# A change to a kernel

A Trainium2 kernel in raw Bass. Each change is traced through the code before it is run; then its result is given, and at the end why.

## The inputs

From the reference program:

~~~python
D_MODEL = 1024
BATCH = 1
SEQ = 512
DEPTH = 2
DEEPNORM_ALPHA = (2 * DEPTH) ** 0.25
DEEPNORM_BETA = (8 * DEPTH) ** -0.25
LN_EPS = 1e-5
CONV_CH = D_MODEL
CONV_WIDTH = 31
SSM_INNER = D_MODEL
SSM_HEAD_DIM = 64
SSM_HEADS = SSM_INNER // SSM_HEAD_DIM
SSM_GROUPS = 2
SSM_HPG = SSM_HEADS // SSM_GROUPS
SSM_STATE = 128
SSM_CONV = 4
SSM_CHUNK = 128
SSM_XBC = SSM_INNER + 2 * SSM_GROUPS * SSM_STATE
EVEN_IN = 2 * CONV_CH + SSM_INNER + SSM_XBC + SSM_HEADS
EVEN_MIX = CONV_CH + SSM_INNER
GLA_HEADS = 4
GLA_DK_TOTAL = D_MODEL // 2
GLA_DV_TOTAL = D_MODEL
GLA_DK = GLA_DK_TOTAL // GLA_HEADS
GLA_DV = GLA_DV_TOTAL // GLA_HEADS
GLA_RANK = 16
GLA_TAU = 16.0
GLA_CHUNK = 64
ODD_IN = 2 * GLA_DK_TOTAL + 2 * GLA_DV_TOTAL + GLA_RANK
MEM_LEN = 256
XA_HEADS = 4
XA_HEAD_DIM = D_MODEL // XA_HEADS
D_FF = 4 * D_MODEL
N_EVEN = (DEPTH + 1) // 2
N_ODD = DEPTH // 2
DEPTH_2 = 1
HEAD_DIM = 64
BLOCK = 128
RMS_EPS = 1e-6
SUBLN_EPS = 1e-5
A_HEADS = 4
B_HEADS = 8
B_KV_HEADS = 2
def setup_inputs(seed=0):
    out = dict(first_inputs(seed))
    for name, value in second_inputs(seed + 1).items():
        if name != "x":
            out[name + "_2"] = value
    return out
def setup_inputs(seed=0):
    import zlib
    import numpy as np
    out = dict(_drawn_inputs(seed))
    spreads = {}
    factors = {'even_conv_b': 8.0,
     'even_conv_ln_g': 8.0,
     'even_conv_ln_b': 8.0,
     'even_ssm_conv_b': 8.0,
     'even_d_skip': 8.0,
     'even_ssm_norm_g': 8.0,
     'odd_b_gate': 5.228,
     'odd_head_norm_g': 8.0,
     'b_forget_2': 8.0,
     'lambda_q1_2': 8.0,
     'lambda_k1_2': 6.87,
     'lambda_q2_2': 5.862,
     'lambda_k2_2': 4.373,
     'subln_gain_2': 4.721,
     'sinks_2': 6.835}
    for name, (base, spread) in spreads.items():
        noise = np.random.default_rng([zlib.crc32(name.encode()), seed]).standard_normal(out[name].shape)
        drawn = base * np.exp(spread * noise) if base else spread * noise
        out[name] = __import__('jax').numpy.asarray(drawn.astype(out[name].dtype))
    for name, factor in factors.items():
        out[name] = (out[name] * factor).astype(out[name].dtype)
    return out
~~~

## The kernel

This version passes the check below. Parts that the changes do not touch are left out, as marked.

~~~python
from contextlib import ExitStack
import concourse.bass as bass
from concourse import mybir
F32 = mybir.dt.float32
F32R = mybir.dt.float32r
ALU = mybir.AluOpType
ACT = mybir.ActivationFunctionType
AX = mybir.AxisListType
P = 128
T = 512
TT = T // P
D = 1024
KC = D // P
PANEL = 256
# ... lines 15 to 22 left out
XBC = 1536
XC = XBC // P
MEM = 256
XH = 4
GH = 4
GV = 256
RAW_SLOTS = 2
W_SLOTS = 4
FM, TM, TM_MEM, FM_MEM, UP = "fm", "tm", "tm_mem", "fm_mem", "up"
RMA, RMB = "rows_a", "rows_b"
def weight_plan():
    plan = []
# ... lines 35 to 47 stand in the diff
    rows("even_out_conv", "even_w_out", 0)
    def attention(i):
        add(f"xq{i}", f"xa_w_q{i}", 0, range(0, D, PANEL), FM)
        rows(f"xo{i}", f"xa_w_o{i}", 0)
    def mlp(i):
        for q in range(4):
            add(f"mlp{i}", f"mlp_w1{i}", 0, range(q * D, (q + 1) * D, PANEL), FM)
            rows(f"mlp{i}", f"mlp_w2{i}", q * D)
    add("xk1a", "xa_w_k1", 0, [0, PANEL], FM_MEM)
    attention(0)
    add("xk1b", "xa_w_k1", 0, [2 * PANEL, 3 * PANEL], FM_MEM)
    mlp(0)
    add("xv1a", "xa_w_v1", 0, [0, PANEL], TM_MEM)
    add("gla_qk", "odd_w_in", 0, range(0, D, PANEL), FM)
    for hd in range(GH):
        add("gla_v", "odd_w_in", 0, [D + GV * hd], TM)
        add("gla_g", "odd_w_in", 0, [2 * D + GV * hd], TM)
    rows("odd_out", "odd_w_out", 0)
    add("xv1b", "xa_w_v1", 0, [2 * PANEL, 3 * PANEL], TM_MEM)
    attention(1)
    mlp(1)
    base = dict(a=0, b=2048, c=3328, gm=5384)
    for n, b in enumerate("abc"):
# ... lines 71 to 82 stand in the diff
    rows("w_o", "w_o_2", 0)
    return plan
PLAN = weight_plan()
NPANEL = len(PLAN)
FIRST_PANEL = {}
for _n, _p in enumerate(PLAN):
    FIRST_PANEL.setdefault(_p[0], _n)
CHUNKS = {FM: 2, TM: 2, FM_MEM: 2, TM_MEM: 1, UP: 4, "kv": 2, RMA: 0, RMB: 4}
CONV_STEPS = KC // 2 * (CONV_W - 1)
PE_TAPS = 16
CHUNK0, _c = [], 0
for _n, _p in enumerate(PLAN):
# ... lines 95 to 103 left out
def stage_chunk(name):
    return CHUNK0[FIRST_PANEL[name]]
# ... lines 106 to 185 left out
def build(nc, w, out):
    with ExitStack() as ctx:
# ... lines 188 to 193 left out
        raw = sb("raw", [P, RAW_SLOTS, KC, PANEL])
# ... lines 195 to 199 left out
        x_hi = sb("x_hi", [P, KC, T], F32R)
        x_lo = sb("x_lo", [P, KC, T], F32R)
# ... lines 202 to 228 left out
        psum = [ctx.enter_context(nc.psum_tensor(f"gemm{i}", [P, 512], F32)) for i in range(GEMM_BANKS)]
# ... lines 230 to 247 left out
        names = ("par_loaded x_loaded small_loaded rows_loaded spilled reloaded mem_loaded lam_loaded out_sent "
                 "a_ready ws_ready gained out_rstd rms_rstd final_loaded first_half out_first out_second dt_abs dt_soft dta_ready seg_ready dte_ready decay_ready skip_ready m_ready xdt_ready xw_ready state_ready "
                 "conv_sum xbc_conv xbc_ready gated ssm_rstd y_gated sq_ready sum_in ln_var ln_rstd ln_xn "
                 "conv_first diag_ready tap_done xbc_first mem_spilled memo_loaded k_out v_out kv_loaded h_ready ln_hi hid_relu unit_max unit_exp p_ready log_ready b_ready eb_ready qkt_ready  "
# ... lines 252 to 290 left out
        Z = h
# ... lines 292 to 319 left out
        YT = area(12288, TT, T)
# ... lines 321 to 343 left out
        def wait_chunk(eng, c):
            eng.wait_ge(chunk_done, c + 1)
            return psum[c % GEMM_BANKS]
# ... lines 347 to 353 left out
        def free_chunk(ins, c):
            ins.then_inc(chunk_free[c % GEMM_BANKS], 1)
# ... lines 356 to 358 left out
        def _(sp):
            def load(n):
                stage, name, row, col, kind = PLAN[n]
# ... lines 362 to 364 left out
                if kind == UP:
                    src = w[name][0:512, col:col + 512].rearrange("(k p) n -> p k n", p=P)
                    for half in range(2):
                        sp.dma_start(raw[:, s, 4 * half:4 * half + 4, :],
                                     src[:, :, half * PANEL:(half + 1) * PANEL]).then_inc(raw_loaded[s], 16)
                    return
                if name == "w_in_2q":
                    a = (col - 2048) // PANEL
                    src = w["w_in_2"][0:D, 2048:2560].rearrange("(k p) (g j d) -> p k j g d", p=P, g=2, d=64)
# ... lines 374 to 384 left out
                if kind in (RMA, RMB):
                    src = w[name][row:row + 512, col:col + 512].rearrange("(k p) n -> p k n", p=P)
# ... lines 387 to 389 left out
                src = w[name][row:row + D, col:col + PANEL].rearrange("(k p) n -> p k n", p=P)
# ... lines 391 to 401 left out
        def _(pool):
# ... lines 403 to 412 left out
            step(pool.affine_select(out=ident[:, :], in_=ident[:, :], compare_op=ALU.not_equal, fill=1.0, base=0,
                                    pattern=[[-1, P]], channel_multiplier=1))
            step(pool.affine_select(out=triu[:, :], in_=triu[:, :], compare_op=ALU.is_ge, fill=0.0, base=0,
# ... lines 416 to 448 left out
            step(pool.iota(R, [[1, T]], base=-384, channel_multiplier=-1, allow_small_or_imprecise_dtypes=True))
            step(pool.affine_select(out=R, in_=R, compare_op=ALU.is_ge, fill=NEG, base=384,
                                    pattern=[[-1, T]], channel_multiplier=1))
            step(pool.tensor_copy(RB, R[:, 256:512]))
            step(pool.affine_select(out=RB[:, 0:P], in_=RB[:, 0:P], compare_op=ALU.is_ge, fill=NEG, base=-1,
# ... lines 454 to 458 left out
        def _(pe):
# ... lines 460 to 479 left out
            def gemm(stage, hi, lo, ready=None, panels=None, wide=None):
                n0 = at["panel"]
                n1 = n0 + panels if panels else n0 + sum(1 for p in PLAN if p[0] == stage)
# ... lines 483 to 502 left out
                for n in range(n0 + 2 if wide else n0, n1):
# ... lines 504 to 515 left out
                    elif kind in (TM, TM_MEM):
                        w_ready(2 * n + 2)
                        a = 2 * n % W_SLOTS
                        for t2 in range(2 if kind == TM else 1):
                            dst = next_chunk()
                            for t in range(2):
                                tok = slice((2 * t2 + t) * P, (2 * t2 + t + 1) * P)
                                for k in range(KC):
                                    operand(k)
                                    ins = product3(dst[:, t * PANEL:(t + 1) * PANEL], hi[:, k, tok], lo[:, k, tok],
# ... lines 526 to 555 left out
            def gemm_rows(stage, hi, lo, ready=None, halves=2, normed=False, between=None, late=False):
                n0 = at["panel"]
                seen = [0]
                def operand(k):
                    if ready is not None and k >= seen[0]:
                        ready(k)
                        seen[0] = k + 1
                def product(dst, t, s, kk, k):
                    cols, tok = slice(512 * kk, 512 * kk + 512), slice(t * P, (t + 1) * P)
                    return product3(dst[:, :], hi[:, k, tok], lo[:, k, tok], piece(w_hi, s)[:, cols],
                                    piece(w_lo, s)[:, cols], k == 0, k == KC - 1)
                for half in range(halves):
                    n = n0 + 2 * half
                    assert PLAN[n][0] == stage and PLAN[n][4] == RMA
                    dst = [None] * TT
                    whole = 2 if normed and half == 1 else 3
                    for j in range(whole):
                        w_ready(2 * n + j + 1)
                        for t in range(TT):
                            if j == 0:
                                dst[t] = next_chunk()
                            for kk in range(2):
                                if t == TT - 1 or not late:
                                    operand(2 * j + kk)
                                ins = product(dst[t], t, 2 * n + j, kk, 2 * j + kk)
                        ins.then_inc(pieces_used, 1)
                        if between is not None and j == 0:
                            between()
                    w_ready(2 * n + 4)
                    for t in range(TT):
                        for j in range(whole, 4):
                            for kk in range(2):
                                if t == TT - 1 or not late:
                                    operand(2 * j + kk)
                                ins = product(dst[t], t, 2 * n + j, kk, 2 * j + kk)
                            if j == 2 and t == TT - 1:
                                ins.then_inc(pieces_used, 1)
                        ins.then_inc(chunk_done, 1)
                at["panel"] = n0 + 2 * halves
# ... lines 595 to 640 left out
            def filled_norm(name, src, stage, loads):
                pe.wait_ge(S["memo_loaded"], 16 * loads)
                gemm(stage, MEMO_HI, MEMO_LO, panels=1)
                turn_rows(name, src)
                gemm(stage, MEMO_HI, MEMO_LO, panels=1)
# ... lines 646 to 652 left out
            gemm("conv_in", x_hi, x_lo, panels=1, ready=lambda k: aux_read(pe, "x", k))
# ... lines 654 to 656 left out
            gemm("conv_in", x_hi, x_lo, panels=1)
            def small_rows(key, n, heads):
                pe.wait_ge(S["ws_ready"], n + 1)
                dst = next_aux(key)
                for k in range(KC):
                    ins = product3(dst[0:heads, :], ws_hi[:, k, 0:heads], ws_lo[:, k, 0:heads], x_hi[:, k, :],
                                   x_lo[:, k, :], k == 0, k == KC - 1)
                ins.then_inc(aux_done, 1)
            small_rows("dt_rows", 0, SH)
            gemm("conv_in", x_hi, x_lo, panels=1)
# ... lines 667 to 683 left out
            def memory_steps(count):
                for _ in range(count):
# ... lines 686 to 691 left out
                    for k in range(KC):
# ... lines 693 to 695 left out
                        else:
                            tok = slice(half * P, half * P + P)
                            ins = product3(at["dst"][:, half * PANEL:(half + 1) * PANEL], MEM_HI[:, k, tok],
# ... lines 699 to 703 left out
            def tile_operands(c):
                tok = slice(SSM_W - 1 + c * P, SSM_W - 1 + (c + 1) * P)
                sums_as_rows(c)
                if c == 0:
                    pe.wait_ge(S["xbc_ready"], XC)
                dst = next_aux("cb", c)
                for g in range(2):
                    ins = pe.matmul(dst[:, g * P:(g + 1) * P], XB[:, 8 + g, tok], XB[:, 10 + g, tok],
                                    start=True, stop=True)
                ins.then_inc(aux_done, 1)
                for half in range(2):
                    dst = next_aux("xs", c, half)
                    for j in range(4):
                        ins = turn(dst[:, j * P:(j + 1) * P], XB[:, 4 * half + j, tok])
                    ins.then_inc(aux_done, 1)
                dst = next_aux("bt", c)
                for g in range(2):
                    ins = turn(dst[:, g * P:(g + 1) * P], XB[:, 8 + g, tok])
                ins.then_inc(aux_done, 1)
            def first_taps():
                chunk_read(pe, stage_chunk("conv_in") + 2 * (KC - 1))
                dst = next_chunk()
                for i in range(PE_TAPS):
                    pe.wait_ge(S["diag_ready"], i + 1)
                    ins = pe.matmul(dst[:, :], DIAG[:, i % 3, :], U[:, KC - 1, i:i + T], start=(i == 0),
                                    stop=(i == PE_TAPS - 1))
                    ins.then_inc(chunk_done if i == PE_TAPS - 1 else S["tap_done"], 1)
            gemm("conv_in", x_hi, x_lo, panels=3)
            turned_memory()
            gemm("conv_in", x_hi, x_lo, panels=2)
# ... lines 734 to 742 stand in the diff
            for c in range(TT):
                tok = slice(SSM_W - 1 + c * P, SSM_W - 1 + (c + 1) * P)
                pe.wait_ge(S["m_ready"], c + 1)
                pe.wait_ge(S["xdt_ready"], c + 1)
                if c:
                    pe.wait_ge(S["state_ready"], c)
                for g in range(2):
                    dst = next_aux("yd", c, g)
                    for j in range(8):
                        ins = pe.matmul(dst[:, 64 * j:64 * j + 64], M[:, 8 * g + j, :], XDT[:, 8 * g + j, :],
                                        start=True, stop=True)
# ... lines 754 to 758 left out
                if c + 1 < TT:
# ... lines 760 to 766 left out
                    tile_operands(c + 1)
# ... lines 768 to 779 left out
            gemm_rows("even_out_ssm", x_hi, x_lo, ready=lambda k: aux_read(pe, "yt", TT - 1, k // 4), halves=1, late=True)
            gemm_rows("even_out_ssm", x_hi, x_lo, halves=1)
            layer_sums("conv", 0)
            gemm_rows("even_out_conv", y_hi, y_lo, normed=True, **y_fill("conv"))
            def cross_attention(i):
                filled_norm(f"m{i}", h, ("xk1a", "xv1b")[i], (1, 3)[i])
                gemm(f"xq{i}", x_hi, x_lo, wide="chunks", **row_fill(f"m{i}", h))
# ... lines 787 to 816 left out
                gemm_rows(f"xo{i}", x_hi, x_lo, ready=lambda k: aux_read(pe, "xpv", i, k), normed=True)
# ... lines 818 to 821 left out
            def mlp(i):
                for q in range(4):
                    gemm(f"mlp{i}", x_hi, x_lo, panels=4, wide=(("chunks", "columns")[i] if q == 0 else None), **(row_fill(f"a{i}", h) if q == 0 else {}))
                    gemm_rows(f"mlp{i}", y_hi, y_lo, normed=(q == 3), **y_fill(f"hid{i}{q}"))
# ... lines 826 to 828 left out
            gemm("gla_qk", x_hi, x_lo, wide="chunks", **row_fill("f0", h))
# ... lines 830 to 846 left out
            def value_gate_products(hd, upto):
                while hd < GH and at["gate"] < upto:
# ... lines 849 to 856 left out
                    ins = product3(at["dst"][:, t * GV:(t + 1) * GV], x_hi[:, k, tok], x_lo[:, k, tok],
# ... lines 858 to 861 left out
            def tile_products(hd, t):
# ... lines 863 to 865 left out
                if t == 0:
                    aux_read(pe, "kend", hd)
                    chunk_read(pe, stage_chunk("gla_v") + 4 * hd + 1)
# ... lines 869 to 886 left out
            gemm("gla_v", x_hi, x_lo, panels=1)
            gemm("gla_g", x_hi, x_lo, panels=1)
# ... lines 889 to 907 left out
            gemm_rows("odd_out", y_hi, y_lo, ready=lambda k: aux_read(pe, "gt", k // 2, k % 2), normed=True)
            cross_attention(1)
            mlp(1)
            def gate_products(b, upto):
                while at["gate"] < upto:
# ... lines 913 to 917 left out
                    ins = product3(at["dst"][:, :], w_hi[:, s % W_SLOTS, k, :], w_lo[:, s % W_SLOTS, k, :],
                                   x_hi[:, k, :], x_lo[:, k, :], k == 0, k == KC - 1)
# ... lines 920 to 940 left out
                    aux_read(pe, name, "T", u, 0)
                    values(u, next_aux(name, "PV", u)).then_inc(aux_done, 1)
                gate_products(b, KC * KC)
                at["gate"] = 0
                at["panel"] += 4
            def turned_output(name, b, n):
                pe.wait_ge(S["y_tm_ready"], n + 1)
                for j in range(4):
                    dst = next_aux(name, j)
                    for t in range(TT):
                        ins = turn(dst[:, t * P:(t + 1) * P], YT[:, t, j * P:(j + 1) * P])
                    ins.then_inc(aux_done, 1)
# ... lines 953 to 960 stand in the diff
                for m in range(2):
                    a = 64 * m
                    pe.matmul(next_aux("A", "S", u, m)[:, 0:(t + 1) * P], QK[a:a + 64, hd, t * P:(t + 1) * P],
                              QK[a:a + 64, 4 + hd, 0:(t + 1) * P], start=True, stop=True).then_inc(aux_done, 1)
            def turns_a(u, dst):
                e = UNIT[("A", u)] % 2
                for kt in range(u[1] + 1):
                    ins = turn(dst[:, kt * P:(kt + 1) * P], EX[:, e, 0, kt * P:(kt + 1) * P])
                return ins
            def values_a(u, dst):
                hd, t = u
                e = UNIT[("A", u)] % 2
                for kt in range(t + 1):
                    ins = pe.matmul(dst[:, 0:P], PT[:, e, kt * P:(kt + 1) * P], BV[:, kt, hd * P:(hd + 1) * P],
                                    start=(kt == 0), stop=(kt == t))
                return ins
            units("a", [(hd, t) for hd in range(4) for t in range(TT)], scores_a, turns_a, values_a)
# ... lines 978 to 984 stand in the diff
                for g in range(2):
                    a = 64 * g
                    lo_key = max(t - 1, 0) * P
                    off = P if t == 0 else 0
                    pe.matmul(next_aux("B", "S", u, g)[:, off:256], QK[a:a + 64, j, t * P:(t + 1) * P],
                              QK[a:a + 64, 4, lo_key:(t + 1) * P], start=True, stop=True).then_inc(aux_done, 1)
            def turns_b(u, dst):
                row = unit_row("b", u)
                for g in range(2):
                    for kk in range(1 if u[1] == 0 else 0, 2):
                        s = slice(g * 256 + kk * P, g * 256 + (kk + 1) * P)
                        ins = turn(dst[:, s], row[:, s])
                return ins
            def values_b(u, dst):
                j, t = u
                e = UNIT[("B", u)] % 2
                for g in range(2):
                    for kk in range(1 if t == 0 else 0, 2):
                        s = slice(g * 256 + kk * P, g * 256 + (kk + 1) * P)
                        ins = pe.matmul(dst[:, g * 64:(g + 1) * 64], PT[:, e, s],
                                        BV[:, t - 1 + kk, g * 64:(g + 1) * 64],
                                        start=(kk == (1 if t == 0 else 0)), stop=(kk == 1))
                return ins
            units("b", [(hd, t) for hd in range(4) for t in range(TT)], scores_b, turns_b, values_b)
# ... lines 1009 to 1021 stand in the diff
            for t in range(TT):
                for s in range(t + 1):
                    ins = pe.matmul(dst[:, 8 * t:8 * t + 8], (triu if s == t else ones)[:, :], sm[:, s, 0:8],
                                    start=(s == 0), stop=(s == t))
            ins.then_inc(aux_done, 1)
            def scores_c(u):
                hd, t = u
                a = 64 * (hd % 2)
                pe.matmul(next_aux("C", "S", u, 0)[:, 0:(t + 1) * P], QK[a:a + 64, hd // 2, t * P:(t + 1) * P],
                          QK[a:a + 64, 4 + hd // 2, 0:(t + 1) * P], start=True, stop=True).then_inc(aux_done, 1)
            def turns_c(u, dst):
                row = unit_row("c", u)
                for kt in range(u[1] + 1):
                    ins = turn(dst[:, kt * P:(kt + 1) * P], row[:, kt * P:(kt + 1) * P])
# ... lines 1036 to 1056 left out
            gemm_rows("w_o", x_hi, x_lo,
# ... lines 1058 to 1060 left out
        def _(act):
# ... lines 1062 to 1088 left out
            def split_to(panel):
                while at["split"] < min(2 * panel + 2, 2 * NPANEL):
                    split_chunk()
            def split_more():
                split_to(at["split"] // 2)
            def split_chunks(upto):
                while at["split"] < min(upto, 2 * NPANEL):
                    split_chunk()
            def rows_split(stage, base=0, half=0, normed=False):
                split_chunks(2 * (FIRST_PANEL[stage] + base + 2 * half) + (6 if normed and half else 7))
# ... lines 1099 to 1105 left out
            def conv_squares(f):
                act.wait_ge(S["conv_sum"], f + 1)
                square(CONV_SQ, f, U[:, f, CONV_W - 1:])
# ... lines 1109 to 1137 left out
            def load_gain(name):
                n = ROW_NORMS.index(name)
                for i, weight in enumerate(("ln_g", "ln_b")):
                    act.dma_start(GAIN[name][:, i, :],
                                  w[weight][n // 3][n % 3].unsqueeze(0).broadcast_to([P, D])).then_inc(gain_loaded, 16)
# ... lines 1143 to 1171 left out
            def stage_keys(stage, half):
                c = stage_chunk(stage) + 2 * half
                if stage == "xk1b" and half == 0:
                    act.wait_ge(S["k_out"], 32)
                for s in range(2):
                    bank = wait_chunk(act, c + s)
                    free_chunk(act.activation(STAGE[:, (2 * half + s) * MEM:(2 * half + s + 1) * MEM], bank[:, 0:MEM],
                                              ACT.Copy), c + s)
                if half:
                    for n in range(4):
                        chunk_read(act, stage_chunk(stage) + n)
                    act.dma_start(k_spill[1][:, 0:D] if stage == "xk1a" else k_spill[1][:, D:2 * D], STAGE)\
                       .then_inc(S["k_out"], 16)
            def stage_values(half):
                c = stage_chunk("xv1a") + half
# ... lines 1187 to 1189 left out
                free_chunk(act.activation(STAGE[:, T * half:T * half + T], bank[:, :], ACT.Copy), c)
# ... lines 1191 to 1194 left out
            def last_values(half):
                c = stage_chunk("xv1b") + half
                bank = wait_chunk(act, c)
                free_chunk(act.activation(VM[:, :, 512 + half * PANEL:512 + (half + 1) * PANEL],
                                          bank[:, :].rearrange("p (t n) -> p t n", t=2), ACT.Copy), c)
            def load_values(i, panels):
                cols = slice(0, panels * PANEL)
                for t in range(2):
                    act.dma_start(VM[:, t, cols].rearrange("p (n c) -> p n c", c=PANEL),
                                  v_spill[i][:, 0:panels * 2 * PANEL].rearrange("p (n t c) -> p t n c", t=2, c=PANEL)[:, t])\
# ... lines 1205 to 1222 left out
            act.dma_start(w_small[:, :, :], w["even_w_in"][:, 4608:4624].rearrange("(k p) n -> p k n", p=P))\
# ... lines 1224 to 1237 left out
            def conv_first(f):
                if f == KC - 1:
                    bank = wait_chunk(act, CONV_CHUNK)
                    act.wait_ge(S["conv_sum"], f - 3)
                    free_chunk(act.activation(CV[:, f % 4, :], bank[:, :], ACT.Identity,
                                              bias=par_col("even_conv_b", f)), CONV_CHUNK)
                    return
                chunk_read(act, stage_chunk("conv_in") + 2 * f)
                if f >= 4:
                    act.wait_ge(S["conv_sum"], f - 3)
                act.activation(CV[:, f % 4, :], U[:, f, 0:T], ACT.Identity, scale=par_col("even_conv_w", f),
                               bias=par_col("even_conv_b", f)).then_inc(S["conv_first"], 1)
            aux_read(act, "par", 3)
            for f in range(KC):
                split_to(FIRST_PANEL["conv_in"] + f + 2)
                c = stage_chunk("conv_in") + 2 * f + 1
                bank = wait_chunk(act, c)
                if f >= 2:
                    chunk_read(act, stage_chunk("conv_in") + 2 * (f - 2))
                free_chunk(act.activation(SG[:, f % 2, :], bank[:, :], ACT.Sigmoid), c)
# ... lines 1258 to 1260 left out
                if f < 4:
                    conv_first(f)
# ... lines 1263 to 1273 left out
            def xbc_silu(j):
                act.wait_ge(S["xbc_conv"], j + 1)
                act.activation(XB[:, j, SSM_W - 1:], TMP[:, j % 2, :], ACT.Silu).then_inc(S["xbc_ready"], 1)
            for j in range(XC):
                if j % 2 == 0:
                    split_to(FIRST_PANEL["xbc"] + j // 2 + 1)
                c = stage_chunk("xbc") + j
                bank = wait_chunk(act, c)
                free_chunk(act.activation(XB[:, j, SSM_W - 1:], bank[:, :], ACT.Copy), c)
                chunk_read(act, c)
                if j >= 2:
                    act.wait_ge(S["xbc_ready"], j - 1)
                act.activation(TMP[:, j % 2, :], XB[:, j, 0:T], ACT.Identity, scale=par_col("even_ssm_conv_w", j),
                               bias=par_col("even_ssm_conv_b", j)).then_inc(S["xbc_first"], 1)
                if j:
                    xbc_silu(j - 1)
                if j in (6, 8):
                    conv_first(j - 2 if j == 6 else 5)
            xbc_silu(XC - 1)
# ... lines 1293 to 1310 stand in the diff
                free_chunk(act.activation(x_plain[:, 0, k, 256:512], bank[:, 0:MEM], ACT.Copy), c)
                if k == KC - 1:
                    for n in range(KC):
                        chunk_read(act, stage_chunk("xk0") + n)
                    act.dma_start(k_spill[0].rearrange("p (a b) -> p a b", b=MEM),
                                  x_plain[:, 0, :, 256:512]).then_inc(S["k_out"], 16)
            def memory_values(n):
                c = stage_chunk("xv0") + n
                bank = wait_chunk(act, c)
                if n:
                    free_chunk(act.activation(VM[:, :, n * PANEL:(n + 1) * PANEL],
                                              bank[:, :].rearrange("p (t n) -> p t n", t=2), ACT.Copy), c)
                    return
                dst = x_plain[:, 1, 0:4, 384:512]
                free_chunk(act.activation(dst, bank[:, :].rearrange("p (a b) -> p a b", b=P), ACT.Copy), c)
# ... lines 1326 to 1349 left out
            def turned_tile(c):
                tok = slice(c * P, (c + 1) * P)
                for g in range(2):
                    bank = wait_aux(act, ("yt", c, g))
                    for j in range(4):
                        ins = act.activation(x_hi[:, 4 * g + j, tok], bank[:, j * P:(j + 1) * P], ACT.Identity,
                                             scale=par_col("even_ssm_norm_g", 4 * g + j))
                    ins.then_inc(x_hi_done, 1)
            def memory_rows(c, part):
                if c < 2:
                    for k in (4 * c + 2 * part, 4 * c + 2 * part + 1):
                        memory_keys(k)
# ... lines 1362 to 1371 stand in the diff
            split_to(FIRST_PANEL["xk0"] + 1)
            for c in range(TT):
                r = 8 + 4 * (c % 2)
                if c:
                    if c == 3:
                        act.wait_ge(S["k_out"], 16)
                    turned_tile(c - 1)
                if c + 1 < TT:
                    act.wait_ge(S["xdt_ready"], c + 1)
                    for hd in range(SH):
                        ins = act.activation(XW[:, hd, :], XDT[:, hd, :], ACT.Copy, scale=sm[:, r + 1, hd:hd + 1])
                    ins.then_inc(S["xw_ready"], 1)
                if c:
                    memory_rows(c - 1, 1)
                if c < 2:
                    conv_squares(2 + c)
                if c == 3:
                    conv_squares(4)
                    conv_squares(5)
# ... lines 1391 to 1412 left out
            rows_split("even_out_ssm")
            split_chunk()
            for f in (6, 7):
                conv_squares(f)
            act.wait_ge(S["mem_spilled"], 16)
            normalised(lambda k: U[:, k, CONV_W - 1:], lambda k: par_col("even_conv_ln_g", k),
                       lambda k: par_col("even_conv_ln_b", k), ACT.Silu,
# ... lines 1420 to 1422 left out
            rows_split("even_out_ssm", half=1)
            for half in range(2):
                rows_split("even_out_conv", half=half, normed=True)
# ... lines 1426 to 1432 left out
            def cross_attention(i):
                name = f"x{i}"
                for n in range(4):
                    split_to(FIRST_PANEL[f"xq{i}"] + n + 1)
                    for s in range(2):
                        c = stage_chunk(f"xq{i}") + 2 * n + s
                        bank = wait_chunk(act, c)
                        free_chunk(act.activation(XQ[:, 2 * n + s, :], bank[:, :], ACT.Copy, scale=1.0 / 16), c)
# ... lines 1441 to 1464 left out
                for half in range(2):
                    rows_split(f"xo{i}", half=half, normed=True)
# ... lines 1467 to 1470 left out
            def mlp(i):
                st = f"mlp{i}"
                for q in range(4):
                    for k in range(KC):
# ... lines 1475 to 1481 left out
                        free_chunk(act.activation(area(0, 2, T)[:, k % 2, :], bank[:, :], ACT.Relu), c)
# ... lines 1483 to 1485 left out
                    for half in range(2):
                        rows_split(st, 8 * q + 4, half, q == 3)
# ... lines 1488 to 1498 left out
            for j in range(KC):
                if j % 2 == 0:
                    split_to(FIRST_PANEL["gla_qk"] + j // 2 + 1)
                c = stage_chunk("gla_qk") + j
                bank = wait_chunk(act, c)
                free_chunk(act.activation((GQ if j < 4 else GK)[:, j % 4, :], bank[:, :], ACT.Copy,
# ... lines 1505 to 1526 left out
            def panel_rows(hd, i):
                c = stage_chunk("gla_v") + 4 * hd + i
# ... lines 1529 to 1531 left out
                free_chunk(act.activation((GVV, GVV, GG, GG)[i][:, hd % 2, 2 * (i % 2):2 * (i % 2) + 2, :],
                                          bank[:, :].rearrange("p (t n) -> p t n", t=2),
                                          ACT.Copy if i < 2 else ACT.Silu), c)
# ... lines 1535 to 1588 left out
            for half in range(2):
                rows_split("odd_out", half=half, normed=True)
# ... lines 1591 to 1593 left out
            act.dma_start(w_small[:, :, 0:8], w["w_in_2"][:, 4864:4872].rearrange("(k p) n -> p k n", p=P))\
# ... lines 1595 to 1621 left out
            for n_, b in enumerate("abc"):
                scale = 1.0 / 8
                for j in range(4 if b == "b" else KC):
                    if j % 2 == 0:
                        split_to(FIRST_PANEL[f"qk_{b}"] + j // 2 + 1)
                    c = stage_chunk(f"qk_{b}") + j
                    bank = wait_chunk(act, c)
                    free_chunk(act.activation(QK[:, j, :], bank[:, :], ACT.Copy, scale=scale if j < 4 else 1.0), c)
                if b == "b":
                    split_to(FIRST_PANEL["kv_b"] + 1)
                    c = stage_chunk("kv_b")
                    bank = wait_chunk(act, c)
                    free_chunk(act.activation(QK[:, 4, :], bank[:, :], ACT.Copy), c)
                    bank = wait_chunk(act, c + 1)
                    free_chunk(act.activation(BV[:, :, 0:P], bank[:, :].rearrange("p (t n) -> p t n", n=P),
                                              ACT.Copy), c + 1)
                if b == "c":
                    bank = wait_aux(act, ("fc_rows",))
                    free_aux(act.activation(NC[0:8, :], bank[0:8, :], ACT.Copy), ("fc_rows",))
                for stage, dst, func in ((f"v_{b}", BV, ACT.Copy), (f"g_{b}", BG, ACT.Silu)):
                    if stage not in FIRST_PANEL:
                        continue
                    if stage == "g_c":
                        logs()
# ... lines 1646 to 1658 stand in the diff
                def exps(u):
                    e = unit_slot(b, u)
                    hd, t = u
                    act.wait_ge(S["unit_max"], UNIT[(B, u)] + 1)
                    if b == "a":
                        for m in range(2):
                            v = EX[:, e, m, 0:(t + 1) * P]
                            ins = act.activation(v, v, ACT.Exp, bias=mxs[:, e, m:m + 1], accum_out=rs[:, e, m:m + 1])
                    elif b == "b":
                        for g in range(2):
                            v = unit_row(b, u)[:, g * 256 + (P if t == 0 else 0):(g + 1) * 256]
                            act.activation(v, v, ACT.Exp, bias=mxs[:, e, g:g + 1], accum_out=rs[:, e, g:g + 1])
# ... lines 1671 to 1683 left out
                def gate_rows(upto):
                    while at["gate"] < upto:
# ... lines 1686 to 1692 left out
                        c = stage_chunk(f"gm_{b}") + f
                        bank = wait_chunk(act, c)
                        free_chunk(act.activation(GATE[:, f, :], bank[:, :], ACT.Copy), c)
                        split_chunks(2 * first + W_SLOTS + f + 1)
                        at["gate"] += 1
                at["gate"] = 0
                split_chunks(2 * first + W_SLOTS)
# ... lines 1700 to 1721 left out
                for k in range(KC):
                    chunk_read(act, stage_chunk(f"gm_{b}") + k)
# ... lines 1724 to 1734 left out
            for half in range(2):
                rows_split("w_o", half=half)
# ... lines 1737 to 1755 left out
        def _(dve):
# ... lines 1757 to 1774 left out
            def split_chunks(upto):
                while at["split"] < min(upto, 2 * NPANEL):
                    split_chunk()
            def split_to(panel):
                while at["split"] < min(2 * panel + 2, 2 * NPANEL):
                    split_chunk()
# ... lines 1781 to 1831 left out
            def rows_split(stage, base=0, half=0, normed=False):
                split_chunks(2 * (FIRST_PANEL[stage] + base + 2 * half) + (6 if normed and half else 7))
            def add_rows(stage, base, half, t, scale=None):
                c = CHUNK0[FIRST_PANEL[stage] + base + 2 * half + 1] + t
                bank = wait_chunk(dve, c)
                v = h[:, t, 512 * half:512 * half + 512]
                if scale is None:
                    free_chunk(dve.tensor_tensor(v, v, bank[:, :], ALU.add), c)
                else:
                    free_chunk(dve.scalar_tensor_tensor(v, v, scale, bank[:, :], ALU.mult, ALU.add), c)
                return c
            def residual(stage, base=0, half=0, scale=None, norms=0):
                rows_split(stage, base, half)
                if norms:
                    dve.wait_ge(h_full, 8 * norms)
                for t in range(TT):
                    add_rows(stage, base, half, t, scale)
# ... lines 1849 to 1851 left out
            def residual_moments(stage, base=0, scale=None, norms=0, after=lambda t: None, lag=0):
                rows_split(stage, base, 0)
                if norms:
                    dve.wait_ge(h_full, 8 * norms)
                for t in range(TT):
                    c = add_rows(stage, base, 0, t, scale)
                    moments(c, t, 0)
                rows_split(stage, base, 1, lag > 0)
                for t in range(TT + lag):
                    if t < TT:
                        c = add_rows(stage, base, 1, t, scale)
# ... lines 1863 to 1872 left out
            def columns(name, ks, beside=lambda k: None):
# ... lines 1874 to 1880 left out
                for k in ks:
                    key = ("turn", name, k)
                    if name == "rms":
                        bank = wait_aux(dve, key)
                        free_aux(operand_lo(x_hi[:, k, :], x_lo[:, k, :], bank[:, :], x_hi_done, "xh",
                                            par_col("norm_gain_2", k)), key)
                    else:
# ... lines 1888 to 1891 left out
                        operand_lo(x_hi[:, k, :], x_lo[:, k, :], XF[k % 2], x_hi_done, "xh").then_inc(x_ready, 1)
# ... lines 1893 to 1904 left out
            for k in range(KC):
# ... lines 1906 to 1908 left out
                free_aux(operand_lo(x_hi[:, k, :], x_lo[:, k, :], bank[:, :], x_hi_done, "xh"), ("x", k))
# ... lines 1910 to 1916 left out
            def taps(count):
                for _ in range(count):
# ... lines 1919 to 1922 left out
                    if i == 1:
                        dve.wait_ge(S["conv_first"], min(2 * p + 2, KC - 1))
# ... lines 1925 to 1944 left out
            def product(f):
                c = stage_chunk("conv_in") + 2 * f
                chunk_read(dve, c + 1)
                bank = wait_chunk(dve, c)
                free_chunk(dve.tensor_tensor(U[:, f, CONV_W - 1:], bank[:, :], SG[:, f % 2, :], ALU.mult), c)
# ... lines 1950 to 1981 left out
                        taps(1 if i == 1 or j % 2 else 0)
                        dve.wait_ge(dve_step, mine)
                ins.then_inc(S["xbc_conv"], 1)
                if j == 2:
                    dve.wait_ge(S["dt_soft"], 1)
                    step(dve.scalar_tensor_tensor(dt, dt, 0.0, soft, ALU.max, ALU.add))
                    dve.wait_ge(S["a_ready"], 1)
                    dve.scalar_tensor_tensor(sm[:, 0:4, :], dt, -1.0, over(row16[:, 1, :], TT), ALU.mult, ALU.mult)\
                       .then_inc(S["dta_ready"], 1)
            def tile_sums(c):
                r = 8 + 4 * (c % 2)
                bank = wait_aux(dve, ("acs", c))
                free_aux(dve.tensor_copy(sm[:, r, :], bank[:, 0:SH]), ("acs", c))
                aux_read(dve, "acs", c)
            for n in range(4):
                split_to(FIRST_PANEL["z"] + n + 1)
                taps(6)
                if n == 0:
                    tile_sums(0)
                if n == 1:
                    accumulate(0)
                if n == 2:
                    accumulate(1)
            tri2 = over(triu[:, :], 2)
            cb = TMP[:, 0, 0:2 * P].rearrange("p (a b) -> p a b", b=P)
            def differences(c):
                r = 8 + 4 * (c % 2)
                for q in range(4):
                    bank = wait_aux(dve, ("bc", c, q))
                    rows = bank[:, :].rearrange("p (a b) -> p a b", b=P)
                    hs = slice(4 * q, 4 * q + 4)
                    dve.tensor_tensor(sm[:, r + 1, hs], rows[:, :, P - 1], sm[:, r, hs], ALU.subtract)
                    dve.tensor_copy(sm[:, r + 2, hs], rows[:, :, P - 1]).then_inc(S["seg_ready"], 1)
# ... lines 2015 to 2034 left out
            def turned_tile(c):
                tok = slice(c * P, (c + 1) * P)
                for g in range(2):
# ... lines 2038 to 2040 left out
                    for j in range(4):
                        k = 4 * g + j
                        ins = dve.scalar_tensor_tensor(x_lo[:, k, tok], bank[:, j * P:(j + 1) * P],
# ... lines 2044 to 2049 left out
            for c in range(TT):
# ... lines 2051 to 2080 left out
                dve.tensor_tensor(XDT.rearrange("p a b -> p (a b)"), XDT.rearrange("p a b -> p (a b)"), Z[:, c, :],
# ... lines 2082 to 2120 left out
            rows_split("even_out_ssm", half=1)
# ... lines 2122 to 2128 left out
            def cross_attention(i):
# ... lines 2130 to 2149 left out
                for j in range(KC):
                    bank = wait_aux(dve, ("xpv", i, j))
                    free_aux(operand_lo(x_hi[:, j, :], x_lo[:, j, :], bank[:, :], x_hi_done, "xh"), ("xpv", i, j))
# ... lines 2153 to 2246 left out
            def gated_head(hd):
                dve.wait_ge(S["gla_rstd"], hd + 1)
                chunk_read(dve, stage_chunk("gla_v") + 4 * hd + 3)
# ... lines 2250 to 2304 left out
            for n_, b in enumerate("abc"):
                B = b.upper()
                for stage in (f"qk_{b}", f"kv_{b}", f"v_{b}", f"g_{b}"):
                    if stage == "g_c":
# ... lines 2309 to 2327 left out
                def maxima(u):
# ... lines 2329 to 2338 left out
                    elif b == "b":
                        row = unit_row(b, u)
                        off = P if t == 0 else 0
                        for g in range(2):
                            bank = wait_aux(dve, ("B", "S", u, g))
                            s = slice(g * 256 + off, (g + 1) * 256)
                            free_aux(dve.scalar_tensor_tensor(row[:, s], RB[:, off:256],
# ... lines 2346 to 2349 left out
                        step(dve.tensor_reduce(m, row.rearrange("p (a b) -> p a b", a=2)[:, :, off:], AX.X, ALU.max))
                        step(dve.tensor_tensor(m, m, row16[:, 1, hd:hd + 5:4], ALU.max))
                        ins = dve.tensor_scalar(m, m, -1.0, None, ALU.mult)
                    else:
                        row = unit_row(b, u)
                        bank = wait_aux(dve, ("C", "S", u, 0))
                        free_aux(dve.scalar_tensor_tensor(row[:, 0:n], EX[:, hd % 2, 1, 0:n],
# ... lines 2357 to 2359 left out
                        step(dve.tensor_tensor(row[:, n - P:n], row[:, n - P:n], R[:, 0:P], ALU.add))
                        ins = dve.tensor_reduce(mxs[:, e, 0:1], row[:, 0:n], AX.X, ALU.max, negate=True)
# ... lines 2362 to 2402 left out
                split_chunks(2 * FIRST_PANEL[f"gm_{b}"] + W_SLOTS)
# ... lines 2404 to 2407 left out
                for n, u in enumerate(us):
# ... lines 2409 to 2411 left out
                    if n:
                        split_chunks(2 * FIRST_PANEL[f"gm_{b}"] + W_SLOTS + gate_steps(n - 1, len(us)) // KC)
# ... lines 2414 to 2416 left out
                split_chunks(2 * FIRST_PANEL[f"gm_{b}"] + W_SLOTS + KC)
                if b == "a":
                    dve.wait_ge(S["ya_rstd"], 1)
                    rows = YT.rearrange("p t (h d) -> p t h d", d=P)
                    for t in range(TT):
                        at["step"] += 1
                        dve.tensor_tensor(rows[:, t], rows[:, t], spread(sm[:, 9, 4 * t:4 * t + 4], P), ALU.mult)\
# ... lines 2424 to 2432 left out
                for i, f in enumerate(UP_ORDER):
# ... lines 2434 to 2439 left out
                    if n_ == 0:
                        free_chunk(dve.tensor_tensor(m, bank[:, :], GATE[:, f, :], ALU.mult), c)
                    else:
                        free_chunk(dve.tensor_tensor(GATE[:, f, :], bank[:, :], GATE[:, f, :], ALU.mult), c)
# ... lines 2444 to 2446 left out
            for f in UP_ORDER:
                operand_lo(x_hi[:, f, :], x_lo[:, f, :], MG[:, f, :], x_hi_done, "xh").then_inc(x_ready, 1)
            dve.wait_ge(S["reloaded"], 32)
            dve.wait_ge(S["final_loaded"], 16)
            for half in range(2):
                rows_split("w_o", half=half)
# ... lines 2453 to 2490 left out
~~~

## The check

Each version is built for the chip and then run in the instruction-level simulator with its race detector on. The run must end, and the outputs must be finite and agree with the reference within bounds. A version can fail by a data race, a semaphore race, a deadlock, NaN or inf, wrong values, a read of memory that it has not written, or a refusal by the build. The simulator fills memory that was never written with NaN and refuses most reads of bytes that still belong to an earlier tile.

## Change 1, to the kernel above

~~~diff
--- before.py
+++ after.py
@@ -35,13 +35,13 @@
     def add(stage, weight, row, cols, kind):
         for c in cols:
             plan.append((stage, weight, row, c, kind))
-    def rows(stage, weight, row):
-        for c in (0, 512):
+    def rows(stage, weight, row, at=0, halves=2):
+        for c in range(at, at + 512 * halves, 512):
             add(stage, weight, row, [c], RMA)
             add(stage, weight, row + 512, [c], RMB)
     add("conv_in", "even_w_in", 0, range(0, D, P), FM)
     add("xbc", "even_w_in", 0, range(3 * D, 3 * D + XBC, PANEL), FM)
-    add("z", "even_w_in", 0, range(2 * D, 3 * D, PANEL), TM)
+    rows("z", "even_w_in", 0, 2 * D)
     add("xk0", "xa_w_k0", 0, range(0, D, PANEL), FM_MEM)
     add("xv0", "xa_w_v0", 0, range(0, D, PANEL), TM_MEM)
     rows("even_out_ssm", "even_w_out", D)
@@ -71,12 +71,12 @@
         if b == "b":
             add("qk_b", "w_in_2q", 0, [base["b"], base["b"] + PANEL], FM)
             add("kv_b", "w_in_2", 0, [base["b"] + 512], "kv")
-            add("g_b", "w_in_2", 0, [base["b"] + 768, base["b"] + 1024], TM)
+            rows("g_b", "w_in_2", 0, base["b"] + 768, 1)
         else:
             add(f"qk_{b}", "w_in_2", 0, range(base[b], base[b] + D, PANEL), FM)
-            add(f"v_{b}", "w_in_2", 0, range(base[b] + D, base[b] + D + 512, PANEL), TM)
+            rows(f"v_{b}", "w_in_2", 0, base[b] + D, 1)
             g = base[b] + D + 512 + (8 if b == "c" else 0)
-            add(f"g_{b}", "w_in_2", 0, range(g, g + 512, PANEL), TM)
+            rows(f"g_{b}", "w_in_2", 0, g, 1)
         g = base["gm"] + n * D
         add(f"gm_{b}", "w_in_2", 0, range(g, g + D, PANEL), FM)
         add(f"up_{b}", f"w_up_{b}_2", 0, [0, 512], UP)
@@ -734,9 +734,8 @@
             gemm("xbc", x_hi, x_lo, panels=4)
             running_sums(0)
             gemm("xbc", x_hi, x_lo, panels=2)
-            gemm("z", x_hi, x_lo, panels=3)
-            tile_operands(0)
-            gemm("z", x_hi, x_lo, panels=1)
+            gemm_rows("z", x_hi, x_lo, halves=1)
+            gemm_rows("z", x_hi, x_lo, halves=1, between=lambda: tile_operands(0))
             aux_read(pe, "mem", 3)
             first_taps()
             yv = XDT.rearrange("p a b -> p (a b)")
@@ -953,8 +952,8 @@
                 gemm(f"up_{b}", y_hi, y_lo, ready=lambda k: aux_read(pe, name, k))
             turn_rows("rms", XN)
             gemm("qk_a", x_hi, x_lo, wide="columns", **row_fill("rms", XN))
-            gemm("v_a", x_hi, x_lo)
-            gemm("g_a", x_hi, x_lo)
+            gemm_rows("v_a", x_hi, x_lo, halves=1)
+            gemm_rows("g_a", x_hi, x_lo, halves=1)
             chunk_read(pe, stage_end_chunk("g_a") - 1)
             def scores_a(u):
                 hd, t = u
@@ -978,7 +977,7 @@
             turned_output("At", "a", 0)
             gemm("qk_b", x_hi, x_lo)
             gemm("kv_b", x_hi, x_lo)
-            gemm("g_b", x_hi, x_lo)
+            gemm_rows("g_b", x_hi, x_lo, halves=1)
             chunk_read(pe, stage_end_chunk("g_b") - 1)
             def scores_b(u):
                 j, t = u
@@ -1009,13 +1008,13 @@
             turned_output("Bt", "b", 1)
             gemm("qk_c", x_hi, x_lo)
             small_rows("fc_rows", 2, 8)
-            gemm("v_c", x_hi, x_lo)
+            gemm_rows("v_c", x_hi, x_lo, halves=1)
             aux_read(pe, "fc_rows")
             dst = next_aux("fc")
             for t in range(TT):
                 ins = turn(dst[:, 8 * t:8 * t + 8], NC[0:8, t * P:(t + 1) * P])
             ins.then_inc(aux_done, 1)
-            gemm("g_c", x_hi, x_lo)
+            gemm_rows("g_c", x_hi, x_lo, halves=1)
             chunk_read(pe, stage_end_chunk("g_c") - 1)
             pe.wait_ge(S["log_ready"], GH + 1)
             dst = next_aux("cc")
@@ -1293,18 +1292,15 @@
             for f in (6, 7):
                 chunk_read(act, stage_chunk("conv_in") + 2 * f)
             def gate_z(n):
-                split_to(FIRST_PANEL["z"] + n + 1)
-                for t2 in range(2):
-                    c = stage_chunk("z") + 2 * n + t2
+                for t in range(TT):
+                    c = stage_chunk("z") + TT * n + t
                     bank = wait_chunk(act, c)
-                    free_chunk(act.activation(Z[:, 2 * t2:2 * t2 + 2, n * PANEL:(n + 1) * PANEL],
-                                              bank[:, :].rearrange("p (t n) -> p t n", t=2), ACT.Silu), c)
-            for n in range(3):
-                gate_z(n)
-                if n < 2:
-                    conv_squares(n)
-                else:
-                    conv_first(6)
+                    free_chunk(act.activation(Z[:, t, n * 512:(n + 1) * 512], bank[:, :], ACT.Silu), c)
+            conv_squares(0)
+            rows_split("z")
+            gate_z(0)
+            conv_squares(1)
+            conv_first(6)
             def memory_keys(k):
                 c = stage_chunk("xk0") + k
                 bank = wait_chunk(act, c)
@@ -1362,10 +1358,11 @@
                 else:
                     memory_values(2 * c - 4 + part)
                 split_to(FIRST_PANEL["xk0"] + 2 * c + part + 2)
-            split_to(FIRST_PANEL["z"] + 4)
+            split_chunks(2 * FIRST_PANEL["z"] + 9)
             differences(0)
             tile_rows(0)
-            gate_z(3)
+            rows_split("z", half=1)
+            gate_z(1)
             logs()
             decays(0)
             conv_first(KC - 1)
@@ -1646,13 +1643,11 @@
                         act.wait_ge(S["c_abs"], 1)
                         step(act.activation(sm[:, 12:14, :], sm[:, 12:14, :], ACT.Exp, scale=-1.0))
                         act.activation(sm[:, 12:14, :], sm[:, 12:14, :], ACT.Ln, bias=1.0).then_inc(S["c_soft"], 1)
-                    for n in range(2):
-                        split_to(FIRST_PANEL[stage] + n + 1)
-                        for t2 in range(2):
-                            c = stage_chunk(stage) + 2 * n + t2
-                            bank = wait_chunk(act, c)
-                            free_chunk(act.activation(dst[:, 2 * t2:2 * t2 + 2, n * PANEL:(n + 1) * PANEL],
-                                                      bank[:, :].rearrange("p (t n) -> p t n", t=2), func), c)
+                    rows_split(stage)
+                    for t in range(TT):
+                        c = stage_chunk(stage) + t
+                        bank = wait_chunk(act, c)
+                        free_chunk(act.activation(dst[:, t, :], bank[:, :], func), c)
                 logs()
                 us = [(hd, t) for hd in range(8 if b == "c" else 4) for t in range(TT)]
                 B = b.upper()
~~~

### Trace

1. Diff, in order.
- `rows` gains `at` and `halves`. Stages `z`, `v_a`, `g_a`, `g_b`, `v_c`, `g_c` change from TM panels to RMA/RMB pairs, which alters the column and row ranges loaded into `raw` and split into the `W_SLOTS` ring.
- PE: `z` becomes two `gemm_rows` halves, with `tile_operands(0)` run as `between` in the second. The v and g stages become single halves. Each half opens four gemm chunks.
- ACT: `gate_z` takes one bank per token tile, and `conv_squares(0)`, `conv_squares(1)` and `conv_first(6)` move.
- ACT: `split_to(FIRST_PANEL["z"] + 4)` becomes `split_chunks(2 * FIRST_PANEL["z"] + 9)`, followed later by `rows_split("z", half=1)` and `gate_z(1)`.
- ACT: v and g evacuation is per token tile, after `rows_split(stage)`.
- The DVE is not touched.

2. Plan arithmetic. Old `z`: four TM panels of 2 chunks, 8 in all. New `z`: RMA 0, RMB 4, RMA 0, RMB 4, also 8 chunks and 4 panels. `v_a` was 2 × 2 = 4 chunks and is now 0 + 4. Later panel and chunk numbers do not shift. For `g_b`, `range(768+b, 768+b+512, 512)` gives one column start and two row blocks, 0 and 512, so K = 1024 is covered. The old callers of `rows` still get (0, 512). `at` there is only a local parameter.

3. Evacuation indices. `c = stage_chunk("z") + TT * n + t` gives offsets 0..3 for half 0 and 4..7 for half 1. `gemm_rows` calls `next_chunk()` in the order t = 0..3 at j = 0, so bank t holds tokens 128t.. and 512 columns. The output `Z[:, t, n*512:(n+1)*512]` is [128, 512] against a [128, 512] bank. For v and g, `dst[:, t, :]` takes 512 columns from `bank[:, :]`; the old code wrote columns 0..511 of the same tensors. Values and shapes agree.

4. Does moving `conv_squares(0)` ahead of `rows_split("z")` stall ACT? It waits for `conv_sum` >= 1. In the xbc loop ACT has already run `conv_first(4)` at j = 6 and `conv_first(5)` at j = 8, whose `act.wait_ge(S["conv_sum"], f - 3)` required 1 and 2. Both `conv_squares` waits are therefore already met.

5. `conv_first(6)` waits for `conv_sum` >= 3. ACT has then split 2z+7 pieces (z being `FIRST_PANEL["z"]`), where the old code had split 2z+8. Whether the DVE has finished that pair of taps by then depends on the tap count during `conv_in`, which is left out. This point stays open.

6. Ring of pieces, W_SLOTS = 4. Half 0 of `z` uses pieces 2z..2z+3 and half 1 uses 2z+4..2z+7. Piece p goes into the slot of piece p-4, so a writer may fill it only after PE has read p-4. PE in half 1 goes: j = 0 reads 2z+4, `ins.then_inc(pieces_used, 1)`, then `between()`, that is `tile_operands(0)`; only after that does j = 1 read 2z+5. Piece 2z+5 is thus released strictly after PE has issued all of `tile_operands(0)`.

7. ACT against that order. `split_chunks(2z+9)` ends with piece 2z+8, which needs 2z+4, released before `between`. ACT then reaches `differences(0)` and `tile_rows(0)`, and takes 2z+9 only in `rows_split("z", half=1)`, whose bound is 2z+11. ACT's side is consistent.

8. DVE against the same order. Its unchanged loop is `for n in range(4): split_to(FIRST_PANEL["z"] + n + 1)`, with `while at["split"] < min(2 * panel + 2, ...)`.
- n = 0: bound 2z+4, pieces through 2z+3.
- n = 1: bound 2z+6.
- n = 2: bound 2z+8, last piece 2z+7, needing 2z+3, which ends half 0.
- n = 3: bound 2z+10, last piece 2z+9, needing 2z+5.
So the DVE stops at n = 3 until PE has left `tile_operands(0)`. The body of `split_chunk` is left out, but a write to that `w_lo` slot without this wait would overwrite an operand PE has yet to read.

9. Can PE leave `tile_operands(0)` while the DVE stands at n = 3? `acs` is copied out at n = 0 by `tile_sums(0)`, so the entry is possible. The function then opens `cb`, two `xs` and `bt` after `sums_as_rows(0)`, whose body is left out; the `("bc", c, q)` banks with q = 0..3 most naturally come from there. That is about eight aux results. PSUM has eight banks per partition (the Trainium skill's page on PSUM), and `gemm_rows` holds four gemm chunks open at once, leaving at most four for aux. PE must therefore wait for consumers to release banks partway through.

10. Who releases them? The DVE's `differences(c)` reads `bc` and raises `seg_ready`, and its `cb` and `tri2` views are set up for the mask product. All of these stand after the n loop in DVE program order, so none has run. ACT's `differences(0)`, by its place and name, needs `seg_ready`, though its body is left out. The circle is: DVE split of 2z+9 waits for PE's use of 2z+5; PE waits in `tile_operands(0)` for an aux bank; that bank waits for DVE code after the loop.

11. A second route closes the same circle. If the DVE forms the low part from ACT's high part, it also needs ACT's piece 2z+9, which ACT makes only after `differences(0)`. In the old code the DVE's n = 3 needed pieces 2z+4 and 2z+5 of the third TM panel, which `gemm("z", ..., panels=3)` finished before `tile_operands(0)`. No such circle existed.

12. Remaining stages. v and g have no `between`. `rows_split(stage)` asks for three pieces past the half, freed by j = 0, 1, 2 of the same half. The following g stage or gm panels then continue the ring. The DVE's matching split lines for these are left out.

13. Weighing. Indices, shapes and chunk counts agree. The fault met first is the DVE's stale bound 2z+10 beside ACT's lowered 2z+9, and it does not depend on schedule. The unseen bodies of `split_chunk` and `sums_as_rows` are the remaining doubt. The forecast is that the run stops with PE, DVE and ACT waiting on each other.

Verdict before the run: it deadlocks (chance of passing: 13 in 100).

### Result

The version deadlocked.

~~~text
DeadlockException: Deadlock detected!
simulate(): machine quiescent with 64 timeline(s) still parked — deadlock:
  core 0 I-103: parked on SemWait { wait: SyncWait { sync_type: semaphore, id: 103, ant_name: Some("w_lo_ready"), wait_mode: sem_ge_imm, wait_value: Some(38), wait_reg: None }, receive_overhead_ns: 0 }
  core 0 I-13242: parked on SemWait { wait: SyncWait { sync_type: semaphore, id: 149, ant_name: Some("seg_ready"), wait_mode: sem_ge_imm, wait_value: Some(1), wait_reg: None }, receive_overhead_ns: 4 }
  core 0 I-1639: parked on SemWait { wait: SyncWait { sync_type: semaphore, id: 113, ant_name: Some("aux_free3"), wait_mode: sem_ge_imm, wait_value: Some(5), wait_reg: None }, receive_overhead_ns: 29 }
~~~

## Trying a fix

Steps 8 to 10 found it: at n = 3 the DVE demands piece 2z+9. The message fits with z = 14: w_lo_ready stands below 38 = 2z+10, seg_ready below 1 and aux_free3 below 5. The repair must hold n = 3 at ACT's bound, 2z+9, so that the DVE can leave the loop.

~~~diff
--- before.py
+++ after.py
@@ -1990,5 +1990,5 @@
                 aux_read(dve, "acs", c)
             for n in range(4):
-                split_to(FIRST_PANEL["z"] + n + 1)
+                split_chunks(2 * FIRST_PANEL["z"] + min(2 * n + 4, 9))
                 taps(6)
                 if n == 0:
~~~

The first three bounds stay 2z+4, 2z+6 and 2z+8. The last becomes 2z+9, whose piece 2z+8 needs only 2z+4, read before tile_operands(0), so the DVE can go on to raise seg_ready. The new risk is piece 2z+9: a later, left-out DVE split has to make it before PE needs it for xk0. The old code had to extend its splits there anyway, so a pass is likely. Chance of passing: 77 in 100.

The patched version passed the check.

The pass confirms that the DVE's bound at n = 3 was the fault: holding it at 2z+9 cures the cycle and keeps the row-wise `z` with `tile_operands(0)` between its pieces. The patched version was not run on a chip. It gives up one piece of DVE split lead in that loop. The forecast's later split of piece 2z+9 rests on left-out lines; the pass shows that it comes in time.

## Why change 1 failed

The rule comes from the code: a split may not demand a slot that is freed only after work that waits for something the splitter does after that split. In the passing kernel PE finished three TM panels, pieces through 2z+5, before `tile_operands(0)`, so bound 2z+10 could be met.

A chip would hang too, since these are unsatisfiable semaphore waits, a hang cause that the Trainium skill's debugging page lists; not run.

The trace in hindsight. The forecast was right. Steps 6 and 8 decided it and hold.

Steps 9 and 10 took the `bc` banks from the unseen `sums_as_rows` and inferred at most four aux banks; the parked `aux_free3` and `seg_ready` waits bear out a PE stall there. Step 8 also rested on the unseen `split_chunk`; the unmet `w_lo_ready` wait supports it.

Step 5's doubt about `conv_first(6)` is settled, since the patched version passes with that call and ACT's bounds unchanged. Step 11's second route is conditional, and the result does not separate it from the first. The trace named no second fault.

To carry over. When a GEMM's pieces are released in a new order around interleaved work, recompute every splitter's bound on each engine, the unedited ones included, against the piece released last before that work. Then ask whether that work needs code the splitter runs afterwards.
